# A change to a kernel

A Trainium2 kernel in raw Bass. Each change is traced through the code before it is run; then its result is given, and at the end why.

## The inputs

From the reference program:

~~~python
D_MODEL = 1024
BATCH = 1
SEQ = 512
DEPTH = 1
DEC_BATCH = 8
DEC_SEQ = 4
PAST_LEN = 4096
PAGE_SIZE = 128
N_MEM = 256
EPS = 1e-6
ML_HEADS = 4
ML_DH = D_MODEL // 8
ML_W = ML_HEADS * ML_DH
ML_CONV = 4
ML_CHUNK = 64
RW_DH = 64
RW_HEADS = (D_MODEL // 2) // RW_DH
RW_W = RW_HEADS * RW_DH
RW_LORA_W = 64
RW_LORA_A = 64
RW_LORA_G = 128
RW_IN = 3 * RW_W + RW_LORA_W + RW_LORA_A + RW_LORA_G
RW_GN_EPS = 64e-5
XA_HEADS = 4
XA_DH = D_MODEL // 8
XA_W = XA_HEADS * XA_DH
N_BRANCH = 3
BR_W = D_MODEL // 2
IN_W = 2 * ML_W + ML_W + ML_W + 2 * ML_HEADS + RW_IN + XA_W + N_BRANCH * D_MODEL
PK_HEADS = 8
PK_NKEYS = 128
PK_N_EXP = PK_NKEYS * PK_NKEYS
PK_DKEY = 256
PK_TOPK = 16
PK_BLOCK = 128
kernel_name = 'hybrid_mlstm_rwkv7_memattn_peer_step'
~~~

The reference program's inputs, by name, type and shape:

~~~text
x_prompt: float32 [1, 512, 1024]
x_sample: float32 [8, 4, 1024]
state_mlstm_C: float32 [1, 8, 4, 128, 128]
state_mlstm_n: float32 [1, 8, 4, 128]
state_mlstm_m: float32 [1, 8, 4]
state_mlstm_conv: float32 [1, 8, 3, 1024]
state_rwkv_S: float32 [1, 8, 8, 64, 64]
state_rwkv_shift: float32 [1, 8, 1792]
cache_mem_k: float32 [1, 8, 256, 4, 128]
cache_mem_v: float32 [1, 8, 256, 4, 128]
mem_prompt: float32 [1, 256, 1024]
norm_mix: float32 [1, 1024]
w_in: float32 [1, 1024, 7432]
ml_conv_w: float32 [1, 4, 1024]
ml_conv_b: float32 [1, 1024]
ml_gate_b: float32 [1, 8]
ml_norm_w: float32 [1, 512]
rw_mu: float32 [1, 1792]
rw_w0: float32 [1, 512]
rw_w2: float32 [1, 64, 512]
rw_a0: float32 [1, 512]
rw_a2: float32 [1, 64, 512]
rw_g2: float32 [1, 128, 512]
rw_kk: float32 [1, 512]
rw_ka: float32 [1, 512]
rw_rk: float32 [1, 8, 64]
rw_ln_w: float32 [1, 512]
rw_ln_b: float32 [1, 512]
mem_norm: float32 [1, 1024]
w_mk: float32 [1, 1024, 512]
w_mv: float32 [1, 1024, 512]
w_branch: float32 [1, 3, 512, 1024]
w_out: float32 [1, 1024, 1024]
norm_ffn: float32 [1, 1024]
pk_wq: float32 [1, 1024, 2048]
pk_k1: float32 [1, 128, 128]
pk_k2: float32 [1, 128, 128]
pk_u: float32 [1, 16384, 1024]
pk_v: float32 [1, 16384, 1024]
norm_final: float32 [1024]
~~~

## The kernel

This version passes the check below. Parts that the changes do not touch are left out, as marked.

~~~python
from contextlib import ExitStack
import concourse.bass as bass
from concourse import mybir
F32 = mybir.dt.float32
F32R = mybir.dt.float32r
U32 = mybir.dt.uint32
I32 = mybir.dt.int32
ALU = mybir.AluOpType
ACT = mybir.ActivationFunctionType
AX_X = mybir.AxisListType.X
P = 128
D = 1024
DT = D // P
TP = 512
NB, NS = 8, 4
TS = NB * NS
T = TP + TS
NTT = TP // P + 1
MH = 4
RH, RD = 8, 64
RP = RH // 2
CH = 64
# ... lines 23 to 25 left out
PH, PK, NK = 8, 16, 128
# ... lines 27 to 37 left out
NSLOT = 4
# ... lines 39 to 48 left out
NGT = 128
ND = T - NGT
EB = 32
NEB = ND // EB
EQT = 4
NQT = NK // EQT
NOH = 4
# ... lines 56 to 66 stand in the diff
    o = ["ms0", "gi", "gf"] + [f"qk{n}" for n in range(8)] + [f"v{t}" for t in range(NTT)] + ["gt"]
# ... lines 68 to 99 left out
    for n in range(DT):
# ... lines 101 to 107 stand in the diff
ORDER = product_order()
# ... lines 109 to 123 left out
SLOT, TURN, MADE = product_slots()
# ... lines 125 to 140 left out
WS = weight_stream()
# ... lines 142 to 156 stand in the diff
    a = ap.unsqueeze(axis)
    shape = list(a.shape)
    shape[axis] = n
    return a.to_broadcast(shape)
class Steps:
    def __init__(self, eng, own):
        self.eng, self.own, self.n = eng, own, {}
    def __call__(self, ins, sem=None):
        sem = self.own if sem is None else sem
        k = id(sem)
        self.n[k] = self.n.get(k, 0) + 1
        ins.then_inc(sem, 1)
        self.eng.wait_ge(sem, self.n[k])
def hybrid_layer(nc, a, o):
    ctx = ExitStack()
    with ctx:
        def sb(name, shape, dt=F32, stack=ctx):
            return stack.enter_context(nc.sbuf_tensor(name, shape, dt))
        sems = {}
        def S(name):
            if name not in sems:
                sems[name] = ctx.enter_context(nc.semaphore(name))
            return sems[name]
        XT = sb("XT", [P, DT, T])
# ... lines 181 to 205 stand in the diff
        part = ExitStack()
        arena = sb("arena", [P, AREN], stack=part)
        part.close()
        SGB = sb("SGB", [P, 3, T], stack=part)
        TMP = sb("TMP", [P, 2, T], stack=part)
        YM = sb("YM", [P, 2, T], stack=part)
        DH, DL, YH, YL = [sb(n, [P, DT, T], F32R, part) for n in ("DH", "DL", "YH", "YL")]
# ... lines 213 to 235 stand in the diff
        GQ = sb("GQ", [P, 2, NEB, EQT, EB])
        AIN = sb("AIN", [P, NAX, ND])
        WH, WL = [sb(n, [P, NRING, ND], F32R) for n in ("WH", "WL")]
        PS = ctx.enter_context(nc.psum_tensor("PS", [P, NSLOT, 2, 512], F32))
        def carve(at, *shapes, arena=arena):
            out = []
            for shape in shapes:
                n = 1
                for d in shape:
                    n *= d
                v = arena[:, at:at + n]
                if len(shape) > 1:
                    names = "abcd"[:len(shape)]
                    v = v.rearrange("p (" + " ".join(names) + ") -> p " + " ".join(names),
                                    **{names[i]: shape[i] for i in range(len(shape) - 1)})
# ... lines 251 to 256 stand in the diff
                    (NTT, 3, MH), (8, 27), (8, 24), (NTT,), (NTT,), (NTT,), (NTT,), (TS,), (2,), (NB,), (1 + NB,), (NB,))
        CV = DD.rearrange("p a b -> p (a b)")[:, 0:2 * T].rearrange("p (a b) -> p a b", a=2)
        rows = BR[0:MH, 4:12]
# ... lines 260 to 264 left out
        RPD, TW, LW, AG, KN, SQB, CC, EW, EN, EP, KPB, OMK, WA, _ = carve(
            bt, (2, 1 + TP + NB * 5), (T,), (T,), (T,), (T,), (T,), (T,), (T,), (T,), (T,), (T,), (RP,),
            (512,))
        ZB, AKM, RM, _ = carve(bt, (2, 9, RP, CH), (4, RP, CH), (4, 2, RP, CH))
        TR, U0S, US, INV, _ = carve(0, (2, 3, RP, CH), (RP, RD), (RP, RD), (4, RP, CH),
                                    arena=BR[:, 4:12].rearrange("p a b -> p (a b)"))
        ABS, QSS, MS, XS, AM, UVS, BKTS, UVE, _ = carve(
            bt, (RH, 2 * TS), (RH, TS), (RH, TS), (RH, TS), (2, RP, NB, TS), (RH, RD), (RP, P), (2, NB, RD))
        YC, YQ, _ = carve(bt, (T,), (T,))
        (MEM, MN, MKT, MV, PA, PAT, KB, VBM, XM, PM, PT3, c1, c2, c3, _) = carve(
            0, (DT, NMEM), (DT, NMEM), (MH, NMEM), (2, 512), (2, 4, NMEM), (2, 512), (2, NB * NMEM),
            (2, NB * NMEM), (MH, NB, TS), (2, MH, NB, TS), (2, P), (4,), (4,), (4,))
        XQ = BR[:, 8:12]
        (QT, SC, SC2, _) = carve(0, (3, T), (4, NTT, P), (4, NTT, P), arena=arena2)
        (V16, IX, IF, CAND, CAND2, EQ, TOP, PX, P8, P5, P3, P1, ROW0, ROWB, AFX, BFX, KSEL, GAT, e1, at2) = carve(
            2 * P * EB, (NPT, 16, PK), (NPT, 16, PK), (NPT, 16, PK), (PH, NCAND), (PH, NCAND), (2, P, PK), (PH, PK),
# ... lines 281 to 292 stand in the diff
        def take(eng, key):
            eng.wait_ge(mm, NO[key] + 1)
            return slot(key)
        def give(eng, ins, key):
            s = ev[SLOT[key]]
            ins.then_inc(s, 1)
            eng.wait_ge(s, TURN[key] + 1)
        def barrier(eng, k):
            eng.sem_inc(bar, 1)
            eng.wait_ge(bar, 4 * k + max(0, k - 4))
        def halves(x):
            return x.rearrange("p (a n) -> p a n", a=2)
# ... lines 305 to 308 left out
        def slot_free(eng, i):
            eng.wait_ge(ev[i], MADE[i])
# ... lines 311 to 317 left out
        def _(sp):
# ... lines 319 to 321 left out
            sp.dma_start(vec[:], a["vecs"]).then_inc(S("ldv"), 16)
            for i, (_, name, k0, nk, c0, wd, _) in enumerate(WS):
                if i >= NW:
                    sp.wait_ge(mm, NO[WS[i - NW][6]] + 1)
                src = a[name][k0 * P:(k0 + nk) * P, c0:c0 + wd].rearrange("(k p) n -> p k n", p=P)
                sp.dma_start(W[:, i % NW, 0:nk, 0:wd], src).then_inc(wl[i % NW], 16)
            sp.wait_ge(bar, 16)
            def load_raw(s):
                if s >= NRING:
                    sp.wait_ge(S("lo"), s - NRING + 1)
                src = a["uT"][:, s].rearrange("p k n -> p (k n)") if s < NK else a["vT"][:, s - NK]
                sp.dma_start(RAW[:, s % NRING], src).then_inc(S(f"raw{s % NRING}"), 16)
            def store_gates(k):
                sp.wait_ge(S("ge"), 8 * (k + 1))
                sp.dma_start(gate_table[:, :, k * EQT * EB:(k + 1) * EQT * EB].rearrange("g p n -> p g n"),
                             GST[:, k % 2].rearrange("p (g e) t -> p g (e t)", e=EQT)).then_inc(S(f"gw{k % 2}"), 16)
            def load_act(e):
# ... lines 339 to 345 stand in the diff
                sp.dma_start(GQ[:, q % 2].rearrange("p a b c -> p (a b c)"), gate_table[q]).then_inc(S(f"lg{q % 2}"), 16)
            stores = {copy_slot(8 * k + 7) + 6: k for k in range(NEB)}
            assert len(stores) == NEB and max(stores) < NK
# ... lines 349 to 352 left out
            for i in range(2):
                sp.wait_ge(S(f"gw{i}"), 16 * ((NEB + 1 - i) // 2))
# ... lines 355 to 364 left out
            for i in range(4):
                sp.wait_ge(S("hn"), 3 * DT + 2 * i + 2)
                sp.dma_start(o["yT"].rearrange("(k p) t -> p k t", p=P)[:, 2 * i:2 * i + 2],
                             YO[:, 2 * i:2 * i + 2]).then_inc(S("oy"), 16)
            sp.wait_ge(S("oy"), 64)
        @block.gpsimd
        def _(pool):
# ... lines 372 to 382 stand in the diff
            fill(blk[:], 0.0)
            for h in range(2):
                fill(blk[h * RD:(h + 1) * RD, h * RD:(h + 1) * RD], 1.0)
# ... lines 386 to 426 left out
            fill(reset[:], 1.0)
            fill(reset[:, 0:TP].rearrange("p (a b) -> p a b", b=CH)[:, :, 0:1], 0.0)
            fill(reset[:, TP:T].rearrange("p (a b) -> p a b", b=NS)[:, :, 0:1], 0.0)
# ... lines 430 to 436 stand in the diff
            fill(VX[:, :, :, P:P + 1], 1.0)
            fill(NU, 0.0)
            fill(GTM, 1.0)
            pool.sem_inc(S("const"), 1)
# ... lines 441 to 446 stand in the diff
            pool.dma_start(o["m"], MO[0:MH]).then_inc(S("out"), 16)
# ... lines 448 to 451 left out
            barrier(pool, 1)
# ... lines 453 to 461 stand in the diff
            pool.dma_start(o["S"], ST[:, NC % 2]).then_inc(S("out"), 16)
            pool.wait_ge(S("s0new"), RP)
            pool.dma_start(o["Ss"], S0).then_inc(S("out"), 16)
            pool.wait_ge(S("out"), 112)
# ... lines 466 to 471 stand in the diff
                    pool.dma_start(KB[:, h % 2], a["memkT"][:, h]).then_inc(S(f"ldk{h % 2}"), 16)
# ... lines 473 to 477 left out
            pool.dma_start(o["mk"], MKT).then_inc(S("out"), 16)
# ... lines 479 to 492 stand in the diff
                pool.indirect_dma_start(out=GROW[0:NGT, j % NGR, :], out_offset=None, in_=flat_v,
# ... lines 494 to 511 stand in the diff
            def f(out, in_, func, sem=None, bias=None, scale=None):
                kw = {}
                if bias is not None:
                    kw["bias"] = bias
                if scale is not None:
                    kw["scale"] = scale
                step(nc.scalar.activation(out, in_, func, **kw), sem)
            def out_of(key, out, in_, func, **kw):
                give(act, nc.scalar.activation(out, in_, func, **kw), key)
            def both(key, dst, func, sem=None, **kw):
                ps = take(act, key)
                out_of(key, halves(dst), ps[0:dst.shape[0], :, 0:HALF], func, **kw)
                if sem is not None:
                    act.sem_inc(sem, 1)
# ... lines 526 to 534 left out
            for i in range(2):
                act.wait_ge(S(f"ldx{i}"), 16)
# ... lines 537 to 543 stand in the diff
            f(LR, LR, ACT.Exp, scale=-1.0)
# ... lines 545 to 560 left out
            for t in range(NTT):
                _, m = tcols(t)
                ps = take(act, f"v{t}")
                out_of(f"v{t}", VX[0:m, t, :, 0:P], ps[0:m, 0, :].rearrange("p (h d) -> p h d", h=MH), ACT.Copy)
                act.sem_inc(S("vx"), 1)
            def decays(h):
# ... lines 567 to 571 left out
                act.sem_inc(S("mbr"), 1)
# ... lines 573 to 578 left out
            for h in range(MH):
                both(f"o{h}", SO[:, h, :], ACT.Sigmoid, S("so"))
                if h + 1 < MH:
                    decays(h + 1)
# ... lines 583 to 589 stand in the diff
# ... lines 590 to 630 left out
            def turned(c):
# ... lines 632 to 705 left out
            for k in range(DT):
                nc.scalar.activation(DH[:, k, :], HT[:, k, :], ACT.Copy).then_inc(S("dhi"), 1)
# ... lines 708 to 715 left out
            for n in range(DT):
                if n + 1 < DT:
                    weight_high(3 * DT + n + 1)
                act.wait_ge(ev[SLOT[f"x{n}"]], TURN[f"x{n}"] + 1)
                f(HT[:, n, :], XT[:, n, :], ACT.Square, S("sq"))
            barrier(act, 4)
            table_for_root(HT[:, 0, 0:1])
            root(2, T)
# ... lines 724 to 729 stand in the diff
                        act.wait_ge(S("scf"), q - 3)
                    ps = take(act, f"ps{q}")
                    full_tiles = ND // P
                    f(SC[:, q % 4, 1:1 + full_tiles, :], ps[:, 0, 0:full_tiles * P].rearrange("p (a b) -> p a b", b=P), ACT.Copy)
                    if full_tiles + 1 < NPT:
                        m = PTILES[NPT - 1][1]
                        f(SC[0:m, q % 4, NPT - 1, :], ps[0:m, 1, P:2 * P], ACT.Copy)
# ... lines 737 to 743 stand in the diff
                    act.wait_ge(S("pu"), s - NRING + 1)
                elif s == 0:
                    act.wait_ge(mm, NO["pq15"] + 1)
                nc.scalar.activation(HI[:, s % NRING], RAW[:, s % NRING], ACT.Copy).then_inc(S("hi"), 1)
            def weighted_high(e):
                if e >= NRING:
                    act.wait_ge(S("pu"), NK + e - NRING + 1)
                act.wait_ge(S("gm"), e + 1)
                nc.scalar.activation(WH[:, e % NRING], AIN[:, e % NAX], ACT.Copy).then_inc(S("wh"), 1)
            def gelu(e):
# ... lines 754 to 760 stand in the diff
            def exp_gates(t):
# ... lines 762 to 767 stand in the diff
                    act.wait_ge(S(f"gw{k % 2}"), 16 * (k // 2))
                act.wait_ge(S("ohf"), u + 1)
                nc.scalar.activation(GST[:, k % 2, :, (u % 8) * 4:(u % 8 + 1) * 4].rearrange("p n t -> p t n"),
                                     PS[:, 3, u % 2].rearrange("p (t n) -> p t n", t=4), ACT.Copy).then_inc(S("ge"), 1)
            high(0)
            high(1)
            for s in range(2 * NK):
# ... lines 775 to 782 left out
                if s == NK:
                    store_act(NK - 1)
# ... lines 785 to 792 stand in the diff
# ... lines 793 to 796 left out
        def _(pe):
            made = [0]
            def room(key):
                if key not in KEPT:
                    made[0] += ORDER[made[0]] in KEPT
                    assert ORDER[made[0]] == key, (ORDER[made[0]], key)
                    made[0] += 1
                if TURN[key]:
                    pe.wait_ge(ev[SLOT[key]], TURN[key])
                return slot(key)
            def mul(out, lhsT, rhs, first=True, last=True):
                return nc.tensor.matmul(out, lhsT, rhs, start=first, stop=last)
            def turn(out, in_):
                n = in_.shape[0]
                return nc.tensor.transpose(out, in_, ident[0:n, 0:n])
# ... lines 812 to 826 left out
            def exact(out, w, x, first, last):
                (wh, wlo), (xh, xlo) = w, x
                for c in range(2):
                    mul(out[:, c, 0:HALF], wh, xh[:, c * HALF:(c + 1) * HALF], first, False)
                for c in range(2):
                    mul(out[:, c, 0:HALF], wh, xlo[:, c * HALF:(c + 1) * HALF], False, False)
                for c in range(2):
                    ins = mul(out[:, c, 0:HALF], wlo, xh[:, c * HALF:(c + 1) * HALF], False, last)
                return ins
            def square_sum(ps, k):
                for c in range(2):
# ... lines 838 to 850 stand in the diff
# ... lines 851 to 994 left out
            def chunk_u(c):
                pe.wait_ge(S("inv0"), c + 1)
                pe.wait_ge(S("vbk"), c + 1)
# ... lines 998 to 1004 stand in the diff
# ... lines 1005 to 1166 left out
            for h in range(MH):
# ... lines 1168 to 1176 left out
                ps = room(f"ao{h}")
# ... lines 1178 to 1184 stand in the diff
                for b in range(NB):
                    ins = mul(ps[h * TS:(h + 1) * TS, 0, 0:NMEM], XM[:, h, b, :], KB[:, h % 2, b * NMEM:(b + 1) * NMEM],
# ... lines 1187 to 1189 left out
            ps = room("dt")
# ... lines 1191 to 1197 stand in the diff
                for b in range(NB):
# ... lines 1199 to 1227 left out
            pe.wait_ge(S("in1"), 48)
# ... lines 1229 to 1234 stand in the diff
                    for t, (c0, m) in enumerate(PTILES):
# ... lines 1236 to 1238 left out
            def first_products(s):
                pe.wait_ge(S("lo"), s + 1)
                if s >= NRING:
# ... lines 1242 to 1252 stand in the diff
                pe.wait_ge(S("lo"), s + 1)
                pe.wait_ge(S("wlo"), e + 1)
                for d in (6, 7, 4, 5, 0, 1, 2, 3):
                    if e == 0 and d < 6 and d % 2 == 0:
                        pe.wait_ge(S("af"), NK - 2 + {4: 0, 0: 1, 2: 2}[d])
# ... lines 1258 to 1302 left out
        def _(dve):
            step = Steps(dve, S("dv"))
            def tt(out, x, y, op=ALU.mult, sem=None):
                step(dve.tensor_tensor(out, x, y, op), sem)
            def ts(out, x, s1_, op0, s2_=None, op1=None, sem=None):
                if op1 is None:
                    step(dve.tensor_scalar(out, x, s1_, None, op0), sem)
                else:
                    step(dve.tensor_scalar(out, x, s1_, s2_, op0, op1), sem)
            def stt(out, x, s, y, op0=ALU.mult, op1=ALU.mult, sem=None):
                step(dve.scalar_tensor_tensor(out=out, in0=x, scalar=s, in1=y, op0=op0, op1=op1), sem)
            def tally(out, x, op=ALU.add):
                step(dve.tensor_reduce(out, x, AX_X, op))
            def copy(out, x, sem=None):
                step(dve.tensor_copy(out, x), sem)
# ... lines 1318 to 1323 stand in the diff
                else:
                    ps = take(dve, f"ms{i}")
                    give(dve, dve.tensor_scalar(rstd[:, 0:n], ps[:, 0, 0:n], 1.0 / D, EPS, ALU.mult, ALU.add), f"ms{i}")
# ... lines 1327 to 1360 left out
            for n in range(8):
# ... lines 1362 to 1369 left out
                for j in range(1, 4):
# ... lines 1371 to 1376 stand in the diff
                 "gt")
            def exponents(h):
# ... lines 1379 to 1389 left out
                tt(VB[0:TS], bc(VX[0:TS, NTT - 1, h, :], 1, NB), bc(bexp[0:TS, :], 2, 129), sem=S("kw"))
# ... lines 1391 to 1400 left out
            def turned(h):
# ... lines 1402 to 1409 left out
            for h in range(MH):
# ... lines 1411 to 1429 left out
                dve.sem_inc(S("cnew"), 1)
# ... lines 1431 to 1442 left out
                ts(s3, s3, 1.0 / P, ALU.mult, EPS, ALU.add)
# ... lines 1444 to 1449 stand in the diff
                n = RSEQ[i]
# ... lines 1451 to 1457 left out
                stt(o2, o2, v("mu", n), q[:, :, 1:5], ALU.mult, ALU.add, sem=S("rsh"))
# ... lines 1459 to 1461 left out
            for p in range(RP):
# ... lines 1463 to 1465 left out
                tt(SQB, SQB, SQB, sem=S("kk2"))
# ... lines 1467 to 1534 left out
            def chunk_state(c):
# ... lines 1536 to 1540 left out
                tt(new, new, bc(WE[:, :, c], 2, RD), sem=S("stnew"))
# ... lines 1542 to 1546 left out
            for i in range(NC // 2):
# ... lines 1548 to 1553 left out
                    chunk_start(d + 2)
# ... lines 1555 to 1566 stand in the diff
                                        bc(bc(srm[:].rearrange("p a b -> p (a b)"), 1, RP), 1, 2), ALU.mult), "abs")
# ... lines 1568 to 1572 left out
            dve.sem_inc(S("sinv"), 1)
# ... lines 1574 to 1582 left out
            dve.sem_inc(S("svbk"), 1)
# ... lines 1584 to 1594 left out
            for p in range(RP):
                for x in range(2):
                    tt(UVE[0:2 * TS, x], bc(UVS[0:2 * TS, 2 * p + x, :], 1, NB), bc(bexp[:], 2, RD),
                       sem=S("uve") if x else None)
# ... lines 1599 to 1616 left out
            def below_max(i, q, src):
# ... lines 1618 to 1623 left out
                dve.sem_inc(S("sx"), 1)
            def normalise(i, q):
# ... lines 1626 to 1629 left out
# ... lines 1630 to 1642 stand in the diff
# ... lines 1643 to 1647 left out
# ... lines 1648 to 1654 stand in the diff
                dve.tensor_tensor(GWL[:, i % 2], W[:, WNO[SPLIT[i]] % NW], GWH[:, i % 2].bitcast(F32),
                                  ALU.subtract).then_inc(S("gwlo"), 1)
            def merged_rest(n):
                dve.wait_ge(S("yhi"), n + 1)
                dve.tensor_tensor(YL[:, n, :], YM[:, n % 2, :], YH[:, n, :].bitcast(F32), ALU.subtract).then_inc(S("ylo"), 1)
# ... lines 1660 to 1664 left out
            for i in range(3 * DT):
# ... lines 1666 to 1668 left out
# ... lines 1669 to 1683 stand in the diff
            norm(2, XT, HT, "norm_ffn", T)
# ... lines 1685 to 1698 left out
            for i in range(2 * PH):
                dve.wait_ge(S("sce"), i + 1)
                step(top16([(SC[0:m, i % 4, t, :], SC2[0:m, i % 4, t, :],
# ... lines 1702 to 1710 stand in the diff
                                  ALU.subtract).then_inc(S("lo"), 1)
            def weigh_act(e):
                dve.wait_ge(S(f"ain{e % NAX}"), 16 * (e // NAX + 1))
# ... lines 1714 to 1718 left out
            def weighted_low(e):
                dve.wait_ge(S("wh"), e + 1)
                dve.tensor_tensor(WL[:, e % NRING], AIN[:, e % NAX], WH[:, e % NRING].bitcast(F32),
                                  ALU.subtract).then_inc(S("wlo"), 1)
# ... lines 1723 to 1766 left out
            def candidate_cols(t):
                m = PTILES[t][1]
                row, r0, rb = AFX[0:m, t % 2], ROW0[0:m], ROWB[0:m]
# ... lines 1770 to 1790 left out
            def picks(t):
# ... lines 1792 to 1799 left out
                if t == 0:
# ... lines 1801 to 1807 stand in the diff
                c0, m = PTILES[t]
                dve.wait_ge(S("rows"), t)
                copy(IT[:, :, c0:c0 + m], PS[:, 3, t % 2, 0:3 * P].rearrange("p (a b) -> p a b", a=3)[:, :, 0:m])
            def top_part(t, part):
                (candidate_sums, candidate_rest, candidate_places, candidate_rows, candidate_cols, place_hots, place_keys,
                 picks)[part](t)
# ... lines 1814 to 1830 stand in the diff
# ... lines 1831 to 1836 left out
            for s in range(2 * NK):
# ... lines 1838 to 1844 left out
                for t in range(NPT):
                    if t and s == part_slot(t, 7) + 3:
                        pick_rows(t)
                    for part in range(8):
                        if s == part_slot(t, part):
# ... lines 1850 to 1855 stand in the diff
            dve.wait_ge(S("acc"), P)
            tt(ACC[0:NGT, 0, :], ACC[0:NGT, 0, :], ACC[0:NGT, 1, :], ALU.add, S("accsum"))
            def land(d):
                x = XT[:, d, 0:ND]
                dve.tensor_tensor(x, x, PS[:, d // 2, d % 2, 0:ND], ALU.add).then_inc(S("fin"), 1)
            dve.wait_ge(S("pu"), 2 * NK)
            for d in (0, 1, 6, 7):
                land(d)
            for i in range(2):
                dve.wait_ge(S("accT"), i + 1)
                x = XT[:, 4 * i:4 * i + 4, ND:T]
                dve.tensor_tensor(x, x, PS[:, 0, i, 0:4 * NGT].rearrange("p (a n) -> p a n", a=4), ALU.add).then_inc(S("fin"), 1)
# ... lines 1868 to 1937 left out
~~~

## The check

Each version is built for the chip and then run in the instruction-level simulator with its race detector on. The run must end, and the outputs must be finite and agree with the reference within bounds. A version can fail by a data race, a semaphore race, a deadlock, NaN or inf, wrong values, a read of memory that it has not written, or a refusal by the build. The simulator fills memory that was never written with NaN and refuses most reads of bytes that still belong to an earlier tile.

## Change 1, to the kernel above

~~~diff
--- before.py
+++ after.py
@@ -56,11 +56,15 @@
 NRING = 3
 NAX = 4
 NGR = 6
+NGU = 3
+TILES = {"M": (0, 18, 1), "R": (18, 16, 1), "A": (34, 10, 2), "G": (44, 56, 2), "Q": (100, 28, 2)}
+assert sum(n for _, n, _ in TILES.values()) == NK
 PTILES = [(ND, NGT)] + [(c, min(P, ND - c)) for c in range(0, ND, P)]
 NPT = len(PTILES)
 FIN = {0: 5, 1: 5, 2: 7, 3: 8, 4: 9, 5: 10, 6: 6, 7: 6}
 ACC_FROM = 16
 HALF = T // 2
+NCBLK = 2088
 AREN = 28400
 AREN2 = 19200
 def product_order():
@@ -101,7 +105,7 @@
         for j in range(3):
             o += [f"gb{n}_{j}", f"gg{n}_{j}"]
     o += [f"x{n}" for n in range(DT)]
-    o += ["ms2", "pq0"]
+    o += ["ms2", "pq0", "xt"]
     for i in range(1, 16):
         o += [f"pq{i}", f"ps{i - 1}"]
     return o + ["ps15"]
@@ -142,15 +146,22 @@
 WNO = {w[0]: i for i, w in enumerate(WS)}
 SPLIT = [f"gg{n}_{j}" for n in range(DT) for j in range(3)] + [f"x{n}" for n in range(DT)]
 def part_slot(t, part):
-    return 2 + 8 * t + part
+    return 2 + 10 * t + part
 def hots_slot(u):
-    return part_slot(NPT, 4) + u // 2
+    return part_slot(NPT - 1, 7) + 4 + u * 58 // (8 * NEB)
 def units_slot(u):
     return hots_slot(u) + 1
 def copy_slot(u):
     return hots_slot(u) + 2
 def units_at(slot_of, s):
     return [u for u in range(8 * NEB) if slot_of(u) == s]
+def dotted_by(s):
+    first, even, early = part_slot(0, 7) + 5, part_slot(NPT - 1, 7) + 5, 16
+    if s < even:
+        return max(0, s - first) * early // (even - first)
+    return min(P, early + (s - even) * (P - early) // (NK - 2 - even))
+def dot_slot(j):
+    return min(s for s in range(NK) if dotted_by(s + 1) > j)
 def gathered_by(e):
     return min(P, max(0, (e - ACC_FROM) * P // (NK - 2 - ACC_FROM)))
 def bc(ap, axis, n):
@@ -181,25 +192,11 @@
         vec = sb("vec", [P, NVEC])
         ident = sb("ident", [P, P])
         ones = sb("ones", [P, P])
-        blk = sb("blk", [P, P])
-        tri = sb("tri", [P, P])
-        rmask = sb("rmask", [P, 2, CH])
-        low16 = sb("low16", [P, CH])
-        up16 = sb("up16", [P, CH])
-        upoff = sb("upoff", [P, CH])
-        id2 = sb("id2", [P, CH])
-        smask = sb("smask", [TS, TS])
-        slow = sb("slow", [TS, TS])
-        srm = sb("srm", [2 * TS, 2, TS])
-        bmask = sb("bmask", [P, NB, TS])
-        bexp = sb("bexp", [2 * TS, NB])
-        reset = sb("reset", [P, T])
-        sel = sb("sel", [MH, MH, P])
         iota = sb("iota", [P, P])
         rstd = sb("rstd", [P, T])
         warm = sb("warm", [P, 1])
-        PCOL = sb("PCOL", [P, 1])[:]
         early = ExitStack()
+        CBLK = sb("CBLK", [P, NCBLK], stack=early)
         HT = sb("HT", [P, DT, T], stack=early)
         W = sb("W", [P, NW, DT, P], stack=early)
         BR = sb("BR", [P, 12, T], stack=early)
@@ -213,23 +210,30 @@
         GWH, GWL = [sb(n, [P, 2, DT, P], F32R, part) for n in ("GWH", "GWL")]
         part.close()
         early.close()
-        AX = sb("AX", [P, NAX, T])
+        AX = sb("AX", [P, NAX, ND])
         IT = sb("IT", [P, 3, ND])
         WGT, GATG, ACTG = [sb(n, [P, P]) for n in ("WGT", "GATG", "ACTG")]
         EIDX = sb("EIDX", [P, 2, P], U32)
-        assert NAX * T + 3 * ND + 5 * P <= DT * T
-        sb("HTrest", [P, DT * T - NAX * T - 3 * ND - 5 * P])
+        GU = [sb(f"GU{i}", [P, D]) for i in range(NGU - 1)]
+        spare = NCBLK + DT * T - NAX * ND - 3 * ND - 5 * P - (NGU - 1) * D
+        assert spare >= 0
+        sb("spare", [P, spare])
         HI, LO_ = [sb(n, [P, NRING, DT * P], F32R) for n in ("HI", "LO")]
-        XH, XL = [sb(n, [P, DT, T], F32R, part) for n in ("XH", "XL")]
+        XH, XL = [sb(n, [P, DT, ND], F32R, part) for n in ("XH", "XL")]
+        OH = sb("OH", [P, NOH, 2, 4, P], stack=part)
+        part.close()
+        sb("XHL", [P, 2 * DT * ND], stack=part)
+        TQ = sb("TQ", [P, 4, D], stack=part)
         part.close()
         GROW = sb("GROW", [P, NGR, D], stack=part)
         ACC = sb("ACC", [P, 2, D], stack=part)
         part.close()
         YO = sb("YO", [P, DT, T], stack=part)
         part.close()
-        sb("XHL", [P, 2 * DT * T])
+        sb("XHLOH", [P, 2 * DT * ND + NOH * 8 * P])
         RAW = sb("RAW", [P, NRING, DT * P])
-        OH = sb("OH", [P, NOH, 2, 4, P])
+        XTOK = sb("XTOK", [P, D])
+        GU.append(sb(f"GU{NGU - 1}", [P, D]))
         arena2 = sb("arena2", [P, AREN2], stack=part)
         part.close()
         GST = sb("GST", [P, 2, P, EB])
@@ -251,6 +255,19 @@
                 out.append(v)
                 at += n
             return out + [at]
+        (blk, tri, rmask, low16, up16, upoff, id2, smask, slow, srm, bmask, bexp, reset, sel, used) = carve(
+            0, (P,), (P,), (2, CH), (CH,), (CH,), (CH,), (CH,), (TS,), (TS,), (2, TS), (NB, TS), (NB,), (T,), (MH, P),
+            arena=CBLK)
+        assert used == NCBLK
+        smask, slow, srm, bexp, sel = smask[0:TS], slow[0:TS], srm[0:2 * TS], bexp[0:2 * TS], sel[0:MH]
+        low = 26336
+        top = arena[:, low + D:low + 2 * D]
+        chunk_rest = BR[:, 4:12].rearrange("p a b -> p (a b)")[:, 3 * D:4 * D]
+        tile_in = {"M": [arena[:, low:low + D]], "R": [chunk_rest],
+                   "A": [arena[:, low - D:low], arena[:, low:low + D]], "Q": [TQ[:, 0], TQ[:, 1]]}
+        tile_out = {"M": [top], "R": [arena[:, AREN - D:AREN]], "A": [top, arena[:, low - 2 * D:low - D]],
+                    "G": [top, CBLK[:, 0:D]], "Q": [TQ[:, 2], TQ[:, 3]]}
+        tile_in["G"] = tile_in["A"]
         (QKP, QK, VX, SO, CN, CO, MB, DD, DS, NU, HH, SQ, KW, VB, QM, QS, GTM, CT, CHI, s1, s2, s3, s4, EI, GB, M0, MO, EIL,
          _) = carve(0, (8, 3 + TP + NB * 7), (8, T), (NTT, MH, 129), (MH, T), (MH, NB, 129), (MH, 129), (2, T + TS),
                     (4, 512), (TS,), (NTT, 129), (NTT, P), (NTT, P), (NTT, P), (NB, 129), (NB, TS), (TS,),
@@ -281,12 +298,12 @@
             (PH, PK), (P,), (P,), (P,), (P,), (P,), (P,), (2, P), (2, P), (2, P), (2, PH, PK), (PH,), arena=arena2)
         assert at2 <= AREN2, at2
         IX, PX, P8, P5, P3, P1 = [x.bitcast(U32) for x in (IX, PX, P8, P5, P3, P1)]
-        table_a = nc.dram_tensor("table_a", [NK, P, T], F32, kind="Internal").ap()
+        table_a = nc.dram_tensor("table_a", [NK, P, ND], F32, kind="Internal").ap()
+        u_rows = nc.dram_tensor("u_rows", [NK, P, 4, 2 * P], F32, kind="Internal").ap()
         gate_table = nc.dram_tensor("gate_table", [NQT, P, NEB * EQT * EB], F32, kind="Internal").ap()
         mm = S("mm")
         ev = [S(f"ev{i}") for i in range(NSLOT)]
         wl = [S(f"wl{i}") for i in range(NW)]
-        ld = S("ld")
         bar = S("bar")
         def slot(key):
             return PS[:, SLOT[key]]
@@ -339,7 +356,7 @@
                 sp.wait_ge(S(f"st{e % NAX}"), 16 * (e // NAX + 1))
                 if e >= NAX:
                     sp.wait_ge(S("wlo"), e - NAX + 1)
-                sp.dma_start(AIN[:, e % NAX], table_a[e, :, 0:ND]).then_inc(S(f"ain{e % NAX}"), 16)
+                sp.dma_start(AIN[:, e % NAX], table_a[e]).then_inc(S(f"ain{e % NAX}"), 16)
             def load_gates(q):
                 if q >= 2:
                     sp.wait_ge(S("gm"), EQT * (q - 1))
@@ -372,11 +389,25 @@
             step = Steps(pool, S("pl"))
             def fill(tile, value):
                 step(pool.memset(tile, value))
+            def turn_tiles(phase):
+                first, n, depth = TILES[phase]
+                for i in range(first, first + n + depth):
+                    k = i - depth
+                    if k >= first:
+                        pool.wait_ge(S("tr"), k + 1)
+                        pool.dma_start(u_rows[k].rearrange("(b c) q x -> q c b x", b=4),
+                                       tile_out[phase][(k - first) % depth].rearrange("(q c) (b x) -> q c b x", q=4, b=4)
+                                       ).then_inc(S(f"tout{k % 2}"), 16)
+                    if i < first + n:
+                        pool.dma_start(tile_in[phase][(i - first) % depth], a["uT"][:, i].rearrange("p k n -> p (k n)")
+                                       ).then_inc(S(f"tin{i % 2}"), 16)
+                for i in range(2):
+                    pool.wait_ge(S(f"tout{i}"), 16 * ((first + n + 1 - i) // 2))
             def keep(tile, pattern, base, row):
                 step(pool.affine_select(out=tile, in_=tile, compare_op=ALU.is_ge, fill=0.0, base=base,
                                         pattern=pattern, channel_multiplier=row))
             fill(ones[:], 1.0)
-            pool.sem_inc(S("ones"), 1)
+            pool.sem_inc(S("const"), 1)
             fill(ident[:], 0.0)
             step(pool.affine_select(out=ident[:], in_=ident[:], compare_op=ALU.not_equal, fill=1.0, base=0,
                                     pattern=[[-1, P]], channel_multiplier=1))
@@ -430,7 +461,6 @@
             fill(sel[:], 1.0)
             keep(sel[:], [[-1, MH], [0, P]], 0, 1)
             keep(sel[:], [[1, MH], [0, P]], 0, -1)
-            step(pool.iota(PCOL, [[0, 1]], base=ND, channel_multiplier=1, allow_small_or_imprecise_dtypes=True))
             step(pool.iota(iota[:], [[1, P]], base=0, channel_multiplier=0, allow_small_or_imprecise_dtypes=True))
             for n in range(8):
                 fill(QKP[:, n, 0:3], 0.0)
@@ -441,6 +471,7 @@
             for dst, src, n in ((CHI, "convT", "in0"), (CN, "cnT", "in1"), (M0[0:MH], "m0T", "in2"),
                                 (GB[0:MH], "gateb", "in3")):
                 pool.dma_start(dst, a[src]).then_inc(S(n), 16)
+            turn_tiles("M")
             pool.wait_ge(S("ctail"), 8)
             pool.dma_start(o["conv"], CT).then_inc(S("out"), 16)
             pool.wait_ge(S("gates"), 1)
@@ -453,9 +484,10 @@
             for i in range(2):
                 fill(RPD[:, i, 0:1], 0.0)
             fill(ST, 0.0)
-            pool.sem_inc(S("rzero"), 1)
+            pool.sem_inc(S("const"), 1)
             for dst, src, n in ((SH, "shT", "in0"), (WA, "wa", "in1"), (G2, "g2", "in2"), (S0, "s0T", "in3")):
                 pool.dma_start(dst, a[src]).then_inc(S(n), 16)
+            turn_tiles("R")
             pool.wait_ge(S("rwin"), 2 * NRW)
             pool.dma_start(o["shift"], LO).then_inc(S("out"), 16)
             pool.wait_ge(S("stnew"), NC)
@@ -466,6 +498,8 @@
             barrier(pool, 2)
             pool.dma_start(MEM, a["memT"].rearrange("(k p) t -> p k t", p=P)).then_inc(S("in0"), 16)
             for r in range(2):
+                if r:
+                    turn_tiles("A")
                 for h in (2 * r, 2 * r + 1):
                     if r:
                         pool.wait_ge(mm, NO[f"ds{h - 2}"] + 1)
@@ -479,14 +513,18 @@
             pool.dma_start(o["mv"], MV).then_inc(S("out"), 16)
             pool.wait_ge(S("out"), 144)
             barrier(pool, 3)
+            turn_tiles("G")
             barrier(pool, 4)
             pool.dma_start(KSEL, a["keysT"]).then_inc(S("in1"), 16)
-            flat_a = table_a.rearrange("e p (t n) -> (e p t) n", n=1)
+            turn_tiles("Q")
+            flat_u = u_rows.rearrange("s n q x -> (s n) (q x)")
             flat_v = a["vT"].rearrange("p e n -> (p e) n")
-            def gather_act(j):
-                pool.indirect_dma_start(out=ACTG[0:NGT, j:j + 1], out_offset=None, in_=flat_a,
+            def gather_first(j):
+                if j >= NGU:
+                    pool.wait_ge(S("dot"), j - NGU + 1)
+                pool.indirect_dma_start(out=GU[j % NGU][0:NGT], out_offset=None, in_=flat_u,
                                         in_offset=bass.IndirectOffsetOnAxis(ap=EIDX[0:NGT, 1, j:j + 1], axis=0)
-                                        ).then_inc(S(f"ga{j // EB}"), 16)
+                                        ).then_inc(S(f"gr{j % NGU}"), 16)
             def gather_row(j):
                 if j >= NGR:
                     pool.wait_ge(S("acc"), j - NGR + 1)
@@ -494,18 +532,11 @@
                                         in_offset=bass.IndirectOffsetOnAxis(ap=EIDX[0:NGT, 0, j:j + 1], axis=0)
                                         ).then_inc(S(f"gr{j % NGR}"), 16)
             pool.wait_ge(S("eidx"), 2)
+            for j in range(P):
+                gather_first(j)
             pool.wait_ge(S("pu"), NK)
-            for j in range(NGR):
+            for j in range(P):
                 gather_row(j)
-            for i in range(NAX):
-                pool.wait_ge(S(f"st{i}"), 16 * (NK // NAX))
-            for j in range(EB):
-                gather_act(j)
-            for j in range(P):
-                if j + EB < P:
-                    gather_act(j + EB)
-                if j + NGR < P:
-                    gather_row(j + NGR)
         @block.scalar
         def _(act):
             step = Steps(act, S("ac"))
@@ -537,7 +568,7 @@
                 f(HT[:, 4 * i:4 * i + 4], XT[:, 4 * i:4 * i + 4], ACT.Square, S("sq"))
             table_for_root(HT[:, 0, 0:1])
             root(0, T)
-            act.wait_ge(S("const"), 1)
+            act.wait_ge(S("const"), 2)
             act.wait_ge(S("in0"), 16)
             act.wait_ge(S("gi"), 1)
             f(LR, FR, ACT.Abs)
@@ -583,7 +614,7 @@
                 act.wait_ge(S("hv"), h + 1)
                 f(s3, s3, ACT.Sqrt, S("hs"))
             barrier(act, 1)
-            act.wait_ge(S("rzero"), 1)
+            act.wait_ge(S("const"), 3)
             act.wait_ge(S("in0"), 32)
             def window(i):
                 n = RSEQ[i]
@@ -724,6 +755,12 @@
             for i in range(2 * PH + 1):
                 if i < 2 * PH:
                     both(f"pq{i}", QT[:, i % 3, :], ACT.Copy, S("pqe"))
+                if i == 0:
+                    ps = take(act, "xt")
+                    turned = [ps[:, x].rearrange("t (k q r) -> t k q r", k=4, q=4) for x in range(2)]
+                    into = XTOK[:].rearrange("t (q k r) -> t k q r", q=4, k=8)
+                    f(into[:, 0:4], turned[0], ACT.Copy)
+                    out_of("xt", into[:, 4:8], turned[1], ACT.Copy)
                 if i:
                     q = i - 1
                     if q >= 4:
@@ -737,7 +774,7 @@
                     out_of(f"ps{q}", SC[0:NGT, q % 4, 0, :], ps[0:NGT, 1, 0:P], ACT.Copy)
                     act.sem_inc(S("sce"), 1)
                 if 1 <= i <= DT:
-                    nc.scalar.activation(XH[:, i - 1, :], HT[:, i - 1, :], ACT.Copy).then_inc(S("xhi"), 1)
+                    nc.scalar.activation(XH[:, i - 1, :], HT[:, i - 1, 0:ND], ACT.Copy).then_inc(S("xhi"), 1)
             def high(s):
                 act.wait_ge(S(f"raw{s % NRING}"), 16 * (s // NRING + 1))
                 if s >= NRING:
@@ -754,7 +791,7 @@
                 act.wait_ge(S("pu"), e + 1)
                 if e >= NAX:
                     act.wait_ge(S(f"st{e % NAX}"), 16 * (e // NAX))
-                nc.scalar.activation(halves(AX[:, e % NAX]), PS[:, e % NRING, :, 0:HALF], ACT.Gelu).then_inc(S("af"), 1)
+                nc.scalar.activation(AX[:, e % NAX], PS[:, e % NRING, 0, 0:ND], ACT.Gelu).then_inc(S("af"), 1)
             def store_act(e):
                 act.wait_ge(S("af"), e + 1)
                 act.dma_start(table_a[e], AX[:, e % NAX]).then_inc(S(f"st{e % NAX}"), 16)
@@ -762,6 +799,16 @@
                 m = PTILES[t][1]
                 act.wait_ge(S("gx"), t + 1)
                 f(GAT[0:m, t % 2], GAT[0:m, t % 2], ACT.Exp, S("gxe"))
+            def picked(g):
+                act.wait_ge(S("dot"), EB * (g + 1))
+                x = ACTG[0:NGT, g * EB:(g + 1) * EB]
+                nc.scalar.activation(x, x, ACT.Gelu).then_inc(S("dact"), 1)
+            def gated_hots(u):
+                act.wait_ge(S("oheq"), u + 1)
+                for x in range(4):
+                    hot = OH[:, u % NOH, 1, x]
+                    ins = nc.scalar.activation(hot, hot, ACT.Copy, scale=IT[:, 2, 4 * u + x:4 * u + x + 1])
+                ins.then_inc(S("oh1"), 1)
             def copy_unit(u):
                 k = u // 8
                 if u % 8 == 0 and k >= 2:
@@ -785,8 +832,13 @@
                 for t in range(NPT):
                     if s == part_slot(t, 5):
                         exp_gates(t)
+                for u in units_at(hots_slot, s):
+                    gated_hots(u)
                 for u in units_at(copy_slot, s):
                     copy_unit(u)
+                for g in range(P // EB):
+                    if s == dot_slot(EB * (g + 1) - 1) + 1:
+                        picked(g)
             act.wait_ge(S("fin"), 1)
             table_for_root(ones[:, 0:1])
             for i, k in enumerate((0, 1, 6, 7, 2, 3, 4, 5)):
@@ -838,13 +890,13 @@
                     ins = mul(ps[:, c, 0:HALF], ones[:], HT[:, k, c * HALF:(c + 1) * HALF], k == 0, k == DT - 1)
                 return ins
             ht = lambda k: HT[:, k, :]
-            pe.wait_ge(S("ones"), 1)
+            pe.wait_ge(S("const"), 1)
             ps = room("ms0")
             for k in range(DT):
                 pe.wait_ge(S("sq"), k // 4 + 1)
                 ins = square_sum(ps, k)
             ins.then_inc(mm, 1)
-            pe.wait_ge(S("const"), 1)
+            pe.wait_ge(S("const"), 2)
             w = weights("if")
             for i, key in enumerate(("gi", "gf")):
                 ps = room(key)
@@ -998,7 +1050,7 @@
                 if c:
                     pe.wait_ge(S("stnew"), c)
                 else:
-                    pe.wait_ge(S("rzero"), 1)
+                    pe.wait_ge(S("const"), 3)
                 ps = room(f"u{c}")
                 for p in range(RP):
                     for r in halves_:
@@ -1178,7 +1230,7 @@
                 for s in range(2):
                     ins = mul(ps[:, 0, :], MV[:, s, h * P:(h + 1) * P], PAT[:, s, :], s == 0, s == 1)
                 ins.then_inc(mm, 1)
-            pe.wait_ge(S("xm"), 1)
+            pe.wait_ge(S("masked"), 1)
             for h in range(MH):
                 pe.wait_ge(S(f"ldk{h % 2}"), 16 * (h // 2 + 1))
                 ps = room(f"ds{h}")
@@ -1191,7 +1243,7 @@
             for s in range(2):
                 ins = turn(ps[:, 0, s * P:(s + 1) * P], PA[:, 0, 0, s * P:(s + 1) * P])
             ins.then_inc(mm, 1)
-            pe.wait_ge(S("pm"), 1)
+            pe.wait_ge(S("masked"), 2)
             for h in range(MH):
                 pe.wait_ge(S(f"ldvv{h % 2}"), 16 * (h // 2 + 1))
                 ps = room(f"do{h}")
@@ -1229,6 +1281,11 @@
             for i in range(2 * PH + 1):
                 if i < 2 * PH:
                     project(f"pq{i}", ht, ready=None if i else 2 * DT)
+                if i == 0:
+                    ps = room("xt")
+                    for k in range(DT):
+                        ins = turn(ps[:, k // 4, (k % 4) * P:(k % 4 + 1) * P], HT[:, k, ND:T])
+                    ins.then_inc(mm, 1)
                 if i:
                     pe.wait_ge(S("pqe"), i)
                     ps = room(f"ps{i - 1}")
@@ -1242,11 +1299,12 @@
                     pe.wait_ge(S("af"), s - NRING + 1)
                 else:
                     slot_free(pe, s)
-                ps = PS[:, s % NRING]
+                ps = PS[:, s % NRING, 0, 0:ND]
                 for k in range(DT):
-                    ks = slice(k * P, (k + 1) * P)
-                    ins = exact(ps, (HI[:, s % NRING, ks], LO_[:, s % NRING, ks]), (XH[:, k, :], XL[:, k, :]),
-                                k == 0, k == DT - 1)
+                    uh, ul = [x[:, s % NRING, k * P:(k + 1) * P] for x in (HI, LO_)]
+                    mul(ps, uh, XH[:, k, :], k == 0, False)
+                    mul(ps, uh, XL[:, k, :], False, False)
+                    ins = mul(ps, ul, XH[:, k, :], False, k == DT - 1)
                 ins.then_inc(S("pu"), 1)
             def second_products(e):
                 s = NK + e
@@ -1318,6 +1376,18 @@
             def full(key, fn):
                 ps = take(dve, key)
                 give(dve, fn(ps[:, :, 0:HALF]), key)
+            turned_tiles = [0]
+            def turn_tile(phase):
+                i, (first, n, depth) = turned_tiles[0], TILES[phase]
+                assert first <= i < first + n
+                turned_tiles[0] += 1
+                dve.wait_ge(S(f"tin{i % 2}"), 16 * (i // 2 + 1))
+                k = i - depth
+                if k >= first:
+                    dve.wait_ge(S(f"tout{k % 2}"), 16 * (k // 2 + 1))
+                x, y = tile_in[phase][(i - first) % depth], tile_out[phase][(i - first) % depth]
+                dve.transpose(y.rearrange("p (b k r) -> p b k r", b=4, k=DT), x.rearrange("p (k b r) -> p b k r", k=DT, b=4)
+                              ).then_inc(S("tr"), 1)
             def norm(i, src, dst, g, n):
                 if n == T:
                     full(f"ms{i}", lambda x: dve.tensor_scalar(halves(rstd), x, 1.0 / D, EPS, ALU.mult, ALU.add))
@@ -1371,6 +1441,9 @@
                     stt(cp, QKP[:, n, j:j + TP], v("conv_w", 8 * j + n), cp, ALU.mult, ALU.add)
                     stt(cs, q[:, :, j:j + 4], v("conv_w", 8 * j + n), cs, ALU.mult, ALU.add,
                         sem=S("cv") if j == 3 else None)
+                turn_tile("M")
+            for _ in range(6):
+                turn_tile("M")
             ps = take(dve, "gt")
             copy(GTM[:, 0:4], ps[:, 0, 0:4 * 3 * MH].rearrange("p (a b c) -> p a b c", a=4, b=3))
             give(dve, dve.tensor_copy(GTM[0:TS, 4], ps[0:TS, 0, 4 * 3 * MH:5 * 3 * MH].rearrange("p (b c) -> p b c", b=3)),
@@ -1444,6 +1517,7 @@
                 step(dve.reciprocal(s3, s3), S("hv"))
                 dve.wait_ge(S("hs"), h + 1)
                 tt(HH, HH, bc(s3, 2, P), sem=S("hnorm"))
+                turn_tile("M")
             turned(MH - 1)
             barrier(dve, 1)
             def shift(i):
@@ -1555,12 +1629,16 @@
                 chunk_uu(c)
                 nxt(2)
                 chunk_state(c)
+                turn_tile("R")
                 chunk_u(d)
                 nxt(4)
+                turn_tile("R")
                 chunk_uu(d)
                 chunk_state(d)
+                turn_tile("R")
                 for j in (6, 9, 10):
                     nxt(j)
+                turn_tile("R")
             sl = slice(0, TS)
             ps = take(dve, "abs")
             give(dve, dve.tensor_tensor(split(ABS[0:2 * TS]), banks(ps, 2 * TS, 2 * TS),
@@ -1630,13 +1708,16 @@
                 tt(pa, pa, bc(c2[:, 0:q], 2, NMEM), sem=S("soft"))
             dve.wait_ge(S("xq"), MH)
             for h in range(MH):
-                tt(XM[:, h], bc(XQ[:, h, TP:T], 1, NB), bmask[:], sem=S("xm") if h == MH - 1 else None)
+                tt(XM[:, h], bc(XQ[:, h, TP:T], 1, NB), bmask[:], sem=S("masked") if h == MH - 1 else None)
+            for _ in range(6):
+                turn_tile("A")
             for h in range(MH + 1):
                 if h < MH:
                     ps = take(dve, f"as{h}")
                     below_max(h, 4, ps.rearrange("p a (b n) -> p (a b) n", b=2))
                 if h:
                     normalise(h - 1, 4)
+                    turn_tile("A")
             for h in range(MH):
                 ps = take(dve, f"ds{h}")
                 q = slice(h * TS, (h + 1) * TS)
@@ -1648,7 +1729,7 @@
             for s in range(2):
                 for h in range(MH):
                     tt(PM[:, s, h], bc(PT3[:, s, h * TS:(h + 1) * TS], 1, NB), bmask[:],
-                       sem=S("pm") if s * h == MH - 1 else None)
+                       sem=S("masked") if s * h == MH - 1 else None)
             barrier(dve, 3)
             def weight_rest(i):
                 dve.wait_ge(S("gwhi"), i + 1)
@@ -1669,15 +1750,19 @@
                 dst = TMP[:, i % 2, :] if j else YM[:, n % 2, :]
                 full(f"gb{n}_{j}", lambda x: dve.tensor_tensor(halves(dst), x, halves(SGB[:, i % 3, :]), ALU.mult))
                 dve.sem_inc(S("gated"), 1)
+                turn_tile("G")
                 if j:
                     tt(YM[:, n % 2, :], YM[:, n % 2, :], dst, ALU.add, S("merged") if j == 2 else None)
                 if i and j == 0:
                     merged_rest(n - 1)
+                turn_tile("G")
             merged_rest(DT - 1)
             for i in range(3 * DT + 1, len(SPLIT)):
                 weight_rest(i)
+                turn_tile("G")
                 n = i - 3 * DT - 1
                 full(f"x{n}", lambda x: dve.tensor_tensor(halves(XT[:, n, :]), x, halves(XT[:, n, :]), ALU.add))
+            turn_tile("G")
             n = DT - 1
             full(f"x{n}", lambda x: dve.tensor_tensor(halves(XT[:, n, :]), x, halves(XT[:, n, :]), ALU.add))
             barrier(dve, 4)
@@ -1702,9 +1787,11 @@
                              V16[0:m, t, i, :], IX[0:m, t, i, :]) for t, (_, m) in enumerate(PTILES)]), S("scf"))
                 if 1 <= i <= DT:
                     dve.wait_ge(S("xhi"), i)
-                    ins = dve.tensor_tensor(XL[:, i - 1, :], HT[:, i - 1, :], XH[:, i - 1, :].bitcast(F32), ALU.subtract)
+                    ins = dve.tensor_tensor(XL[:, i - 1, :], HT[:, i - 1, 0:ND], XH[:, i - 1, :].bitcast(F32), ALU.subtract)
                     if i == DT:
                         ins.then_inc(S("xsplit"), 1)
+                for _ in range(2 if i < 14 else 0):
+                    turn_tile("Q")
             def low_part(s):
                 dve.wait_ge(S("hi"), s + 1)
                 dve.tensor_tensor(LO_[:, s % NRING], RAW[:, s % NRING], HI[:, s % NRING].bitcast(F32),
@@ -1801,7 +1888,6 @@
                     dve.tensor_copy(GATG[0:m], GAT[0:m, b].rearrange("p a b -> p (a b)"))
                     dve.scalar_tensor_tensor(out=ROW0[0:m], in0=AFX[0:m, b], scalar=P, in1=BFX[0:m, b], op0=ALU.mult, op1=ALU.add)
                     stt(ROWB[0:m], BFX[0:m, b], P, AFX[0:m, b], ALU.mult, ALU.add)
-                    stt(ROWB[0:m], ROWB[0:m], T, PCOL[0:m].to_broadcast([m, P]), ALU.mult, ALU.add)
                     dve.tensor_copy(EIDX[0:m, 0], ROW0[0:m]).then_inc(S("eidx"), 1)
                     dve.tensor_copy(EIDX[0:m, 1], ROWB[0:m]).then_inc(S("eidx"), 1)
             def pick_rows(t):
@@ -1814,17 +1900,23 @@
             def one_hots(u):
                 if u >= NOH:
                     dve.wait_ge(S("ohf"), u + 1 - NOH)
-                for x in range(4):
-                    a_, b_, g_ = [IT[:, r, 4 * u + x:4 * u + x + 1] for r in range(3)]
-                    dve.tensor_scalar(OH[:, u % NOH, 0, x], iota[:], a_, None, ALU.is_equal)
-                    ins = dve.tensor_scalar(OH[:, u % NOH, 1, x], iota[:], b_, g_, ALU.is_equal, ALU.mult)
-                ins.then_inc(S("oh1"), 1)
+                for i in range(2):
+                    ins = dve.tensor_tensor(OH[:, u % NOH, i], bc(iota[:], 1, 4), bc(IT[:, i, 4 * u:4 * u + 4], 2, P), ALU.is_equal)
+                ins.then_inc(S("oheq"), 1)
+            def dot(j):
+                if j == 0:
+                    dve.wait_ge(ev[SLOT["xt"]], TURN["xt"] + 1)
+                dve.wait_ge(S(f"gr{j % NGU}"), 16 * (j // NGU + 1))
+                row = GU[j % NGU][0:NGT]
+                dve.tensor_tensor_reduce(out=row, in0=row, in1=XTOK[0:NGT], scale=1.0, scalar=0.0, op0=ALU.mult, op1=ALU.add,
+                                         accum_out=ACTG[0:NGT, j:j + 1]).then_inc(S("dot"), 1)
             def accumulate(j):
                 if j % EB == 0:
-                    dve.wait_ge(S(f"ga{j // EB}"), 16 * EB)
+                    dve.wait_ge(S("dact"), j // EB + 1)
                     js = slice(j, j + EB)
                     tt(WGT[0:NGT, js], ACTG[0:NGT, js], GATG[0:NGT, js])
-                dve.wait_ge(S(f"gr{j % NGR}"), 16 * (j // NGR + 1))
+                before = (P - 1 - j % NGR) // NGU + 1 if j % NGR < NGU else 0
+                dve.wait_ge(S(f"gr{j % NGR}"), 16 * (before + j // NGR + 1))
                 row, acc = GROW[0:NGT, j % NGR, :], ACC[0:NGT, j % 2, :]
                 if j < 2:
                     dve.tensor_scalar(acc, row, WGT[0:NGT, j:j + 1], None, ALU.mult).then_inc(S("acc"), 1)
@@ -1850,6 +1942,8 @@
                             top_part(t, part)
                 for u in units_at(hots_slot, s):
                     one_hots(u)
+                for j in range(dotted_by(s), dotted_by(s + 1) if s < NK else 0):
+                    dot(j)
                 for j in range(gathered_by(e), gathered_by(e + 1)):
                     accumulate(j)
             assert gathered_by(NK) == P
~~~

### Trace

1. Hunks in order.
- Constants, order: `NGU`, `TILES`, `NCBLK`; key `"xt"` after `"pq0"`; `part_slot` stride 10; new `hots_slot`, `dotted_by`, `dot_slot`.
- Space: constants move into `CBLK`; `AX`, `XH`, `XL` shrink to `ND`; `GU`, `TQ`, `XTOK` are new; `OH` moves into the overlay, behind `XH` and `XL`; `PCOL` goes.
- Carves and DRAM: `tile_in`, `tile_out`; `table_a` shrinks; `u_rows` is new.
- Pool: `turn_tiles` for M, R, A, G, Q; `gather_first` replaces `gather_act`; `ones`, `rzero` fold into `const`.
- Activation: `xt` evacuation, one-bank `gelu`, `picked`, `gated_hots`.
- PE: `const` 1/2/3, `masked` 1/2, `xt` transposes, one-bank `first_products`.
- DVE: `turn_tile` calls, `masked`, `ROWB` without `T`, `one_hots`, `dot`, new `accumulate` waits.

2. Space. Old floats from the moved constants to the end of `arena2`: 2089 + 4352 + 6144 + 8704 + 3072 + 4096 + 19200 = 47657. New: 2088 + 4352 + 6144 + 10752 + 3072 + 2048 + 19200 = 47656, four bytes less per partition. `spare` = 2088 + 4352 − 1664 − 1248 − 640 − 2048 = 840. The carve ends at 2088, as `assert used == NCBLK` asks.

3. Tile counts. M: 8 + 6 + 4 = 18. R: NC//2 = 4 trips of 4 = 16. A: 6 + 4 = 10. G: 24·2 + 7 + 1 = 56. Q: 14·2 = 28. They sum to 128, and each phase matches `TILES`, so no side is left waiting.

4. Can a tile handshake race? Depth 2, phase A, i=36: `k`=34, pool waits `tr`≥35, stores 34, then reloads slot 0. The DVE's tile 36 waits `tin0`≥304 and `tout0`≥16·18=288, which store 34 completes. Loads 34 and 36 cannot be in flight together, because `tr` 35 follows the DVE's wait on load 34. Depth 1, i=1: pool waits `tr`≥1, stores 0 and reloads; tile 1 waits `tout0`≥16. The last waits, `16 * ((first + n + 1 - i) // 2)`, give 64·16 for each parity at 128. One DMA per semaphore is in flight, so no partial count passes.

5. Can `turn_tiles` block pool while the DVE needs pool? Phase A sits before the loads of KB for h=2, 3. All ten A tiles come before the DVE's `take(dve, f"ds{h}")`, and scores `as*` do not use KB. In phase M, `in0` to `in3` are issued earlier; in R, SH, WA, G2 and S0 are too. The printed lines show no cycle; some waits between are left out.

6. Buffers. The M carve sums to 25984, below `low`=26336. The A carve ends at 20748; the lowest A tile starts at 24288. For G, `SGB` to `GWL` is 21216 + 4096 = 25312, exactly `low - D`. `TR` to `INV` is 3072, exactly where `chunk_rest` starts. The `bt` offset is left out, so R's arena tail cannot be summed. G writes `CBLK[:,0:D]`; `bmask` ends at 1024, and its last printed read precedes barrier 3.

7. `TQ` and `OH` share 19240..23336 of the overlay. Are TQ stores done before `OH` at slot 53? Pool waits on `tout`, then issues `gather_first(0)`; `dot(0)` at s=16 waits on `gr0`, and the first `one_hots` is later on the DVE. Ordered. `ACC` overlaps `OH` too: `accumulate` waits on a row gathered after `pu`≥128, beyond PE's last unit at slot 111.

8. Does the layout agree? The DVE block transpose gives y[32q+r', b, k, c] = x[32q+c, k, b, r']. The store puts it at u_rows[s, 32b+r', q, 32k+c], which is u for row 32b+r', d = 128k+32q+c. `XTOK` is ordered (q, k, r) from HT partition 32q+r of block k. Same order. Row number BFX·128 + AFX matches `(s n)`.

9. The store's SBUF side is `"(q c) (b x) -> q c b x"`: dim 0 steps 32 partitions, dim 1 steps one. The Trainium skill's DMA page warns that a non-leading dim stepping whole partitions builds and runs but mis-addresses on the chip. Here q and c form one uniform run of 128 partitions; the page does not say whether lowering collapses it to a single leading dim, nor how a simulator reads it. This stays open: if uncollapsed and modelled as the chip does, values are wrong.

10. Shared `gr`. Gathers 0..127 give 43, 43, 42 increments; `before` yields the same three numbers. Could row 0's increments meet `dot(126)`'s wait? `dotted_by(126)`=128, so the last dot is in iteration 125; rows wait for `pu`≥128, which needs `lo` 128. Where `low_part` is called is left out; at iteration 126 or later it orders the two. GU reuse is closed by `pool.wait_ge(S("dot"), j - NGU + 1)`.

11. One-hots. Units run over hots 53..110, with copies up to 112 and stores below 119. `pick_rows(4)` is at 52. ACT waits `oheq`, scales in place, and its last increment reaches PE as `oh1`; completion is in order on DVE and ACT. ACT at slot s needs DVE slot s; the DVE needs the `hi` that ACT issues at the head of the same slot, before `gated_hots`, so no cycle. A copy that waits on `gw` finds its store at most a slot or so ahead, within sp's run-ahead of three.

12. `xt`: room, take and give follow `pq0` in every order; 128×128 fp32 transposes fill two banks, four columns blocks each. Rebinding `turned` in ACT follows the chunk uses. `first_products` writes 416 fp32, one bank, and `gelu` reads that bank. HT is dead before GU fills: `eidx` follows the scores of all heads.

13. `const` is raised thrice by pool after waited steps; printed waits take 1, 2, 3. `masked` likewise, 1 then 2, both by the DVE. A left-out wait on `const` cannot be judged. Semaphores: eight added, eight gone.

14. Weighing: counts, overlays, handshakes and row order close. The riskiest access is the store in step 9; its uniform 128-partition run argues for correct data, though the chip warning leaves wrong values as the leading alternative. A pass is expected.

Verdict before the run: it passes the check (chance of passing: 64 in 100).

### Result

The version was refused by the build.

~~~text
AssertionError: Cannot rearrange SBTensorHandle or PSumTensorHandle across different partitions
  line 2014, in kernel: hybrid_layer(nc, a, o)
  line 387, in hybrid_layer: @block.gpsimd
  line 474, in _: turn_tiles("M")
  line 399, in turn_tiles: tile_out[phase][(k - first) % depth].rearrange("(q c) (b x) -> q c b x", q=4, b=4)
~~~

## Trying a fix

The message refuses a rearrange on an SBUF or PSUM handle across different partitions, at line 399 inside `turn_tiles("M")`, the first phase built. That store, which the change added, views `tile_out` as `"(q c) (b x) -> q c b x"`, splitting 128 partitions into 4 groups of 32. Step 9 singled out this access but left open whether it would collapse; the build never reaches that question. The DRAM side cannot use one uniform partition step either: q steps 256 floats and c steps 1024. A repair must keep the partition as dim 0 and still fill the same rows. Changing the row layout would break the one-row gather, so four stores of 32 partitions suit. Each adds 16, so both `tout` waits must count 64 per tile. No other printed line splits an on-chip partition dimension.

~~~diff
--- before.py
+++ after.py
@@ -396,12 +396,14 @@
                     if k >= first:
                         pool.wait_ge(S("tr"), k + 1)
-                        pool.dma_start(u_rows[k].rearrange("(b c) q x -> q c b x", b=4),
-                                       tile_out[phase][(k - first) % depth].rearrange("(q c) (b x) -> q c b x", q=4, b=4)
-                                       ).then_inc(S(f"tout{k % 2}"), 16)
+                        tile = tile_out[phase][(k - first) % depth]
+                        for q in range(4):
+                            pool.dma_start(u_rows[k, :, q].rearrange("(b c) x -> c b x", b=4),
+                                           tile[32 * q:32 * (q + 1)].rearrange("c (b x) -> c b x", b=4)
+                                           ).then_inc(S(f"tout{k % 2}"), 16)
                     if i < first + n:
                         pool.dma_start(tile_in[phase][(i - first) % depth], a["uT"][:, i].rearrange("p k n -> p (k n)")
                                        ).then_inc(S(f"tin{i % 2}"), 16)
                 for i in range(2):
-                    pool.wait_ge(S(f"tout{i}"), 16 * ((first + n + 1 - i) // 2))
+                    pool.wait_ge(S(f"tout{i}"), 64 * ((first + n + 1 - i) // 2))
             def keep(tile, pattern, base, row):
                 step(pool.affine_select(out=tile, in_=tile, compare_op=ALU.is_ge, fill=0.0, base=base,
@@ -1385,5 +1387,5 @@
                 k = i - depth
                 if k >= first:
-                    dve.wait_ge(S(f"tout{k % 2}"), 16 * (k // 2 + 1))
+                    dve.wait_ge(S(f"tout{k % 2}"), 64 * (k // 2 + 1))
                 x, y = tile_in[phase][(i - first) % depth], tile_out[phase][(i - first) % depth]
                 dve.transpose(y.rearrange("p (b k r) -> p b k r", b=4, k=DT), x.rearrange("p (k b r) -> p b k r", k=DT, b=4)
~~~

Each store now slices 32 partitions and splits only the free dimension, with source and destination both [32, 4, 256]. Four DMAs share one semaphore, but store k+2 waits on `tr`, which follows the DVE's wait on store k, so 64 per tile is never reached early. New risks are the larger count, 4096 at the end, and more Pool DMAs. Since the build stopped at its first tile, later faults, such as the 4-D `dve.transpose` or the left-out `low_part` order, may still be hidden. Chance of passing: 62 in 100.

The patched version failed with a semaphore race.

~~~text
SemaphoreRace: Pool (I-2787) increments semaphore 160:gr0 from 688 to 704 and is not ordered after DVE (I-24916)'s wait for it >= 688, which can be met by Pool (I-2779) (incremented it to 688) and also by this update: on hardware the wait may pass after either.
~~~

### A second try, on top of the first

The first patch removed the build's refusal; a second fault that it hid now shows. The first gathers 0, 3, ..., 126 bring `gr0` to 43·16 = 688, and `dot(126)` waits for exactly 688. `gather_row(0)` is on the same semaphore, raising it to 704. Pool is held there only by `pu` reaching `NK`, which orders the increment neither after the DVE's wait nor after the increment by gather 126. Step 10 relied on the left-out place of `low_part`; likely the DVE issues the last one before its final dots, so `pu` can fill first. `gr1` has the same gap between `dot(127)` and `gather_row(1)`. Pool has to see all 128 dots before any row gather; one wait on `dot` ahead of the loop covers `gr0` to `gr2`.

~~~diff
--- before.py
+++ after.py
@@ -538,4 +538,5 @@
                 gather_first(j)
             pool.wait_ge(S("pu"), NK)
+            pool.wait_ge(S("dot"), P)
             for j in range(P):
                 gather_row(j)
~~~

Each dot increments `dot` only after its own wait on `gr`, so `dot` at 128 puts every row increment after all the waits it could satisfy. No cycle arises: `dotted_by(126)` is already 128, the dots need only first gathers, and the first accumulate comes no earlier than product 16 of the second half. The count 128 is reached exactly. What remains is a later fault, in values or in other races, that this stop could still conceal. Chance of passing: 80 in 100.

The patched version passed the check.

The pass bears out both repairs together: the partition split and the missing order on the shared `gr` counts are cured for the check, though the patched version was not run on a chip. The new counts of 64 were not tested apart from the split. The placing of `low_part` in the second cause remains a guess at left-out lines. The second try overstated the need when it said that Pool has to see all 128 dots before any row gather: the last dot wait on `gr0` is that of `dot(126)`, so `gather_row(0)` needs `dot` at 127 only, and `gather_row(1)` is the first that needs 128. The single wait for 128 covers both with a little more order than required; separate semaphores for the row gathers would be another place to mend.

## Why change 1 failed

The builder accepts a rearrange of an `SBTensorHandle` or `PSumTensorHandle` only when the partition axis stays whole; this rule comes from the refusal itself. Before the change no such store existed. For the second fault, an increment outside a wait's count must be ordered after the wait or after the increments it counted. Formerly the activation gathers had `ga` semaphores of their own, and each `gr` carried only row gathers, held back by `acc`.

On a chip. The build refuses this version, so no program exists and nothing reaches a chip.

The trace in hindsight. Step 9 went wrong. It saw dim 0 step 32 partitions and dim 1 step one, then assumed that the pattern builds, leaving only wrong values open. The build refused the call first. The split was fully printed, and the `GST` store pointed the other way: it splits only its free axis, as `"p (g e) t -> p g (e t)"`, and permutes groups on the DRAM side.

Step 10 asked the right question about the shared `gr`, but counted on `pu` and a left-out call for the order. The run of the first patch showed that they do not supply it. The printed lines gave Pool no wait on the last dots before the row gathers, which was reason enough to hold the question open rather than count it closed in step 14.

Step 4's `tout` counts hold for one store DMA per tile; the patched version scales them by four and leaves `tr` and `tin` alone. Step 13 miscounted the semaphores: the diff brings in nine names (`tr`, `tin0`, `tin1`, `tout0`, `tout1`, `dot`, `dact`, `oheq`, `masked`) and drops nine (`ones`, `rzero`, `xm`, `pm`, `ld`, `ga0` to `ga3`), not eight and eight; the balance it drew still holds.

To carry over. When a new DMA takes an SBUF view, check that its rearrange leaves the partition axis whole; a pattern such as `(q c)` on that axis of an `SBTensorHandle` is refused by the builder, so split partitions by slicing into separate DMAs and regroup on the DRAM side. When a second stream of DMAs reuses a semaphore, find what orders its first increments after the first stream's last waits, or after the increments that those waits count.
